# A change to a kernel

A Trainium2 kernel in raw Bass. Each change is traced through the code before it is run; then its result is given, and at the end why.

## The inputs

From the reference program:

~~~python
D_MODEL = 1024
BATCH = 1
SEQ = 512
DEPTH = 2
DEC_BATCH = 8
DEC_SEQ = 4
PAST_LEN = 512
PAGE_SIZE = 128
MIX_WIDTH = D_MODEL
W_A = MIX_WIDTH // 4
W_B = MIX_WIDTH // 4
W_C = MIX_WIDTH // 4
W_D = MIX_WIDTH - W_A - W_B - W_C
A_HEADS = 4
A_HEAD_DIM = W_A // A_HEADS
ROT_DIM = A_HEAD_DIM // 4
ROPE_THETA = 500000.0
IDX_HEADS = 4
IDX_DIM = 32
IDX_ROT_DIM = IDX_DIM // 4
TOPK_MAX = 256
Q_BLOCK = 128
B_HEAD = 64
B_HEADS = W_B // B_HEAD
DECAY_LORA = 32
AAA_LORA = 32
GATE_LORA = 64
B_PROJ = 3 * W_B + DECAY_LORA + AAA_LORA + GATE_LORA
LNX_EPS = 64e-5
C_CONV = 3
D_HEADS = 4
D_BLOCK = W_D // D_HEADS
D_CONV = 4
LRU_C = 8.0
N_EXPERTS = 16
N_GROUPS = 4
EXPERTS_PER_GROUP = N_EXPERTS // N_GROUPS
TOP_K_EXPERTS = 2
D_EXPERT = 256
LN_EPS = 1e-5
DEEPNORM_ALPHA = (2 * DEPTH) ** 0.25
DEEPNORM_BETA = (8 * DEPTH) ** -0.25
A_Q = 0
A_K = A_Q + W_A
A_V = A_K + W_A
A_QI = A_V + W_A
A_KI = A_QI + IDX_HEADS * IDX_DIM
A_WI = A_KI + IDX_DIM
A_END = A_WI + IDX_HEADS
~~~

The reference program's inputs, by name, type and shape:

~~~text
x_prompt: float32 [1, 512, 1024]
x_sample: float32 [8, 4, 1024]
cache_k: float32 [2, 40, 128, 4, 64]
cache_v: float32 [2, 40, 128, 4, 64]
cache_ik: float32 [2, 40, 128, 32]
page_table: int32 [8, 4]
state_rwkv: float32 [2, 8, 4, 64, 64]
state_rwkv_shift: float32 [2, 8, 1, 896]
state_conv_c: float32 [2, 8, 2, 256]
state_conv_d: float32 [2, 8, 3, 256]
state_lru: float32 [2, 8, 256]
w_in: float32 [2, 1024, 3108]
w_out: float32 [2, 1024, 1024]
idx_ln_g: float32 [2, 32]
idx_ln_b: float32 [2, 32]
rwkv_mu: float32 [2, 896]
rwkv_w0: float32 [2, 256]
rwkv_w2: float32 [2, 32, 256]
rwkv_a0: float32 [2, 256]
rwkv_a2: float32 [2, 32, 256]
rwkv_g2: float32 [2, 64, 256]
rwkv_kk: float32 [2, 256]
rwkv_ka: float32 [2, 256]
rwkv_rk: float32 [2, 4, 64]
rwkv_lnx_g: float32 [2, 256]
rwkv_lnx_b: float32 [2, 256]
convc_w: float32 [2, 3, 256]
convd_w: float32 [2, 4, 256]
convd_b: float32 [2, 256]
lru_gx_w: float32 [2, 4, 64, 64]
lru_gx_b: float32 [2, 256]
lru_ga_w: float32 [2, 4, 64, 64]
lru_ga_b: float32 [2, 256]
lru_lam: float32 [2, 256]
ln1_g: float32 [2, 1024]
ln1_b: float32 [2, 1024]
ln2_g: float32 [2, 1024]
ln2_b: float32 [2, 1024]
w_router: float32 [1024, 16]
router_bias: float32 [16]
moe_w_gate: float32 [2, 16, 1024, 256]
moe_w_up: float32 [2, 16, 1024, 256]
moe_w_down: float32 [2, 16, 256, 1024]
~~~

## The kernel

This version passes the check below. Parts that the changes do not touch are left out, as marked.

~~~python
from contextlib import ExitStack
import numpy as np
import concourse.bass as bass
from concourse import mybir
F32 = mybir.dt.float32
I32 = mybir.dt.int32
ALU = mybir.AluOpType
ACT = mybir.ActivationFunctionType
AX = mybir.AxisListType
DM = 1024
SEQ = 512
DEPTH = 2
DB, DS = 8, 4
# ... lines 14 to 16 left out
NS = DB * DS
T = SEQ + NS
TP = SEQ + 64
P = 128
KC = DM // P
NT = SEQ // P
WA = 256
# ... lines 24 to 26 left out
QUART = ACOLS // 4
# ... lines 28 to 52 left out
    at, out = 0, {}
# ... lines 54 to 57 left out
def counts(names):
    return {name: n + 1 for n, name in enumerate(names.split())}
CONST, CONST_W = offsets([
    ("ident", 128), ("causal", 128), ("ones_head", 128),
    ("near_incl", 128), ("near_t", 64), ("far", 64), ("strict_incl", 128),
# ... lines 63 to 69 stand in the diff
    ("cw", 6), ("dw", 8), ("db", 2), ("gxb", 2), ("gab", 2), ("lam", 2),
    ("shift", 56), ("convc", 32), ("convd", 48), ("lru", 16),
    ("lora", 256), ("gxw", 256), ("gaw", 256), ("idxg", 32), ("idxb", 32),
])
SMALL, SMALL_W = offsets([("shift", 63), ("convc", 36), ("convd", 54), ("lru", 18)])
def constants():
    c = np.zeros((P, CONST_W), np.float32)
    def put(name, a):
        at, w = CONST[name]
        a = np.asarray(a, np.float32)
        c[:a.shape[0], at:at + w] = a.reshape(a.shape[0], w)
# ... lines 81 to 90 left out
    own = (s // DS == t // DS) & (s < NS) & (t < NS)
# ... lines 92 to 108 left out
    for name, half in (("q", 8), ("i", 4)):
# ... lines 110 to 112 left out
        put("sin_" + name, np.sin(ang).reshape(5, P, half).transpose(1, 0, 2))
    reset = np.ones(TP, np.float32)
# ... lines 115 to 117 left out
    put("reset", np.broadcast_to(reset, (P, TP)))
    put("ones", np.ones((P, 1)))
    put("group_order", np.broadcast_to(4.0 - np.arange(4), (P, 4)))
    put("expert_order", np.broadcast_to(16.0 - np.arange(16), (P, 16)))
    e = np.arange(NEXP)
# ... lines 123 to 128 stand in the diff
RW_PE = counts("bar0 ab0 bar1 ab1 kar0 d2_0 d2t_0 d2_1 d2t_1 kar1 d4_0 d4t_0 d4_1 d4t_1 tb0 tb1 d8_0 d8_1 tv0 tv1 "
               "x4_0 x4_1 ta0 ta1 x2_0 x2_1 tk0 tk1 x1_0 x1_1 wv0 wv1 xt_0 xt_1 s_bar ft_0 ft_1 s_t s_kar "
               "z1_0 z1_1 s_d2 z2_0 z2_1 s_z s_wv z3_0 z3_1 s_pp pp0 pp1 gx0 gx1 h0 y0 h1 y1 "
               "h_1 s_rc h_2 h_3 s_m0 s_m1 h_4 h_5 h_6 s_y h_7 y_7 s_t0 s_t1")
RW_DVE = counts("q0 dt0 q1 dt1 km0 d2_0 d2_1 km1 d4_0 d4_1 x8_0 x8_1 x4_0 x4_1 x2_0 x2_1 x1_0 x1_1 s_q s_km z1_0 z1_1 s_x "
# ... lines 134 to 145 stand in the diff
    kr_ready=1, tr_mm=6, tr_copied=6, tr_sample=2, idx_mm=3, relu_done=12, rl_used=12,
    lg_mm=4, lg_taken=4, lg_ready=4, p_exp=4, p_ready=4, pt_mm=16, pt_copied=16, pv_mm=4, ya_copied=4,
    s_prep=1, s_idx_mm=1, s_relu=1, s_sums=1, s_tr_mm=1, s_score=1, selected=1, qb_ready=1,
    s_lg_mm=2, s_lg=2, s_max=2, s_exp=2, s_p=2, s_pt_mm=2, s_pt=2, s_pv_mm=2, s_o=2, s_ot_mm=2, attn_done=1,
# ... lines 150 to 160 left out
def tokens(i):
    return P if i < NT else NS
# ... lines 163 to 169 stand in the diff
    m = Map()
    end = 0
    def region(n):
        nonlocal end
        end += n
        return end - n
    def view(at, *shape):
        n = int(np.prod(shape))
        assert at + n <= ARENA, (at, shape)
        v = arena[:, at:at + n]
        if len(shape) == 1:
            return v
        names = "abcd"[:len(shape)]
# ... lines 183 to 189 stand in the diff
    m.param = lambda name: view(PV0 + PARAM[name][0], PARAM[name][1])
    m.small = lambda name: view(OS0 + SMALL[name][0], SMALL[name][1])
    m.params, m.smalls = view(PV0, PARAM_W), view(OS0, SMALL_W)
    m.w_router, m.router_bias = view(WR0, KC, NEXP), view(WR0 + KC * NEXP, NEXP)
    m.x = view(X0, 5, DM)
# ... lines 195 to 197 left out
    m.ln = view(LN0, 2, DM)
    st = view(SM0, 680)
# ... lines 200 to 203 left out
    m.bn, m.mv, m.std = [view(SM0 + 44, 2, 6), view(SM0 + 666, 2, 6)], [st[:, 56:58], st[:, 58:60]], [st[:, 664:665], st[:, 665:666]]
    m.kist = [view(SM0 + 64 + 5 * k, 5) for k in range(4)]
    m.gsig, m.gsel, m.gates = (view(SM0 + 84 + 80 * k, 5, NEXP) for k in range(3))
    m.g16 = [view(SM0 + 324 + 80 * k, 5, NEXP) for k in range(2)]
    m.g4 = [view(SM0 + 564 + 20 * k, 5, 4) for k in range(4)]
    m.g1 = [view(SM0 + 644 + 5 * k, 5) for k in range(3)]
# ... lines 210 to 215 stand in the diff
    m.bonus, m.gb = m.yT[:, 2:4, :], m.yT[:, 6:8, :]
    FMW = 3 + SEQ + DB * 7
    m.wf = [view(R4 + 1024 * k, KC, P) for k in range(3)]
    fm = [view(R4 + 3072 + FMW * k, FMW) for k in range(4)]
    m.fm_p = [f[:, 0:3 + SEQ] for f in fm]
    m.fm_s = [f[:, 3 + SEQ:FMW].rearrange("p (b t) -> p b t", t=7) for f in fm]
    m.conv, m.tap = view(R4 + 3072 + 4 * FMW + T, T), view(R4 + 3072 + 4 * FMW, T)
    m.za_tanh, m.a_lru, m.gelu = (view(R2 + 2 * T * k, 2, T) for k in range(3))
    m.hs = view(R1, 2, T)
    m.ea, m.en, m.ec, m.aa, m.nkk, m.kf, m.bv = (view(R2 + 2 * TP * k, 2, TP) for k in range(7))
    D0 = R2 + 14 * TP
    m.xc, m.gx, m.za = (view(D0 + 2 * T * k, 2, T) for k in range(3))
# ... lines 228 to 245 left out
    m.TB, m.T = view(XT0 + 1024, 2, DB, CH), view(XT0 + 2048, 8, 2, CH)
    m.D, m.attn0, m.BEt, m.E = ([q[:, :, k, :] for q in m.Q] for k in range(4))
# ... lines 248 to 261 left out
    m.gate, m.y2, m.yc = (view(R4 + 2880 + 2 * T * k, 2, T) for k in range(3))
# ... lines 263 to 265 left out
    m.bias, m.score = ([view(at + a, w) for a, w in zip(m.chain_at, m.chain_w)] for at in (X0 + 6 * T, R1 + 7 * TP))
# ... lines 267 to 275 left out
    m.s_lg, m.s_pT = ([view(R4 + at + w * k, w) for k in range(2)] for at, w in ((0, T), (2 * T, PAST)))
# ... lines 277 to 285 left out
    m.before, m.all1 = view(YT0, P), view(YT0 + P, P)
# ... lines 287 to 298 left out
        ps = ctx.enter_context(nc.psum_tensor("ps", [P, 8, 512], F32))
# ... lines 300 to 451 left out
    mul, add = ALU.mult, ALU.add
# ... lines 453 to 549 left out
def tensor_program(pe, s, m, ps):
# ... lines 551 to 590 left out
    def columns(l, *chunks):
        for n in chunks:
            pe.wait_ge((s["wf0_in"], s["wf1_in"], s["wf2_in"])[n % 3], nth(l, f"wf{n % 3}_in", 16 * (n // 3 + 1)))
            if n >= 2:
                pe.wait_ge(s["fm_copied"], nth(l, "fm_copied", n - 1))
            for c in range(KC):
                for h in range(2):
                    mm = pe.matmul(ps[:, 2 + 2 * h + n % 2, 0:HALF], m.wf[n % 3][:, c, :],
                                   m.xT[:, c, h * HALF:h * HALF + HALF], start=c == 0, stop=c == KC - 1)
            mm.then_inc(s["fm_mm"], 1)
# ... lines 601 to 611 left out
    def indexer(l, i):
        if i < 3:
            pe.wait_ge(s["relu_done"], nth(l, "relu_done", 4 * (3 - i)))
        else:
            pe.wait_ge(s["job_out"], nth(l, "job_out", 4))
# ... lines 617 to 642 left out
    def product(l, job, lhsT, rhs):
        if job >= 2:
            pe.wait_ge(s["job_out"], nth(l, "job_out", job - 1))
        width, b = rhs.shape[1], 6 - 6 * (job % 2)
        pe.matmul(ps[:, b, :], lhsT, rhs[:, 0:SEQ], start=True, stop=True)
        pe.matmul(ps[:, b + 1, 0:width - SEQ], lhsT, rhs[:, SEQ:width], start=True, stop=True).then_inc(s["job_mm"], 1)
    def loras(l):
        pe.wait_ge(s["lora_act"], nth(l, "lora_act", 1))
        pe.wait_ge(s["s_relu"], nth(l, "s_relu", 1))
# ... lines 652 to 671 stand in the diff
        else:
            row_projection(l)
        pe.wait_ge(s["const_in"], 64)
        pe.wait_ge(s["params_in"], nth(l, "params_in", 16))
        columns(l, 0, 1)
        head_transposes(l, 0)
        head_transposes(l, 3)
        columns(l, 2)
# ... lines 680 to 682 left out
        columns(l, 3)
        indexer(l, 2)
        columns(l, 4)
# ... lines 686 to 697 stand in the diff
        eye = m.const("eye")
        def v(name):
# ... lines 700 to 702 left out
        def diagonal(out, lhsT, rhs, start=True, stop=True, check=False):
            for h in range(2):
                q = slice(64 * h, 64 * h + 64)
                mm = pe.matmul(out[q], lhsT[q], rhs[q], start=start, stop=stop, skip_group_check=check)
# ... lines 707 to 713 left out
        def wide(bank, lhsT, rhs):
            for k in range(8):
                n = P * (k % 4)
                mm = diagonal(ps[:, bank + k // 4, n:n + P], lhsT(k), rhs(k))
            return mm
        def square(bank, lhsT, rhs):
            for k in range(8):
                mm = diagonal(ps[:, bank, CH * k:CH * k + CH], lhsT[:, k, :], rhs[:, k, :])
            return mm
        def turn(bank, t, g):
            for k in range(8):
                mm = diagonal(ps[:, bank, CH * k:CH * k + CH], cut(t, g, k), eye)
            return mm
# ... lines 727 to 733 stand in the diff
                mm = diagonal(ps[:, 4 + g, CH * k:CH * k + CH], cut(AE, g, k), cut(m.BE, g, k))
            mm.then_inc(s["rw_mm"], 1)
# ... lines 736 to 891 left out
    def y_sums(l, src):
        for p in range(2):
            pe.matmul(ps[:, 4 + p, :], m.const("ones_head"), src[:, p, 0:SEQ], start=True, stop=True)
        for p in range(2):
            mm = pe.matmul(ps[:, 6, NS * p:NS * p + NS], m.const("ones_head"), src[:, p, SEQ:T], start=True, stop=True)
        return mm
# ... lines 898 to 902 left out
    def prompt_attention(l):
# ... lines 904 to 936 left out
        y_sums(l, m.yb).then_inc(s["yn_mm"], 1)
        y_gates(l, (7, 3), slice(0, SEQ))
        logits(0)
# ... lines 940 to 946 stand in the diff
        output(0)
        logits(3)
# ... lines 949 to 954 stand in the diff
        bias = m.bias[3]
        for g in range(2):
# ... lines 957 to 960 left out
            for j in range(4):
                for p in range(2):
                    pe.matmul(ps[32 * j:32 * j + 32, a, :], m.QB[:, p, 4 * g + j, :], m.K[g][:, p, j, :],
                              start=p == 0, stop=False, skip_group_check=True)
            pe.matmul(ps[:, a, :], spread[0:NS, P * g:P * g + P], bias[0:NS, 0:PAST], start=False, stop=True,
                      skip_group_check=True)
# ... lines 967 to 971 left out
    def sample_attention(l):
        for g in range(2):
# ... lines 974 to 979 left out
            pe.transpose(ps[0:NS, 5, 0:P], m.s_lg[g][:, PAST:T], ident).then_inc(s["s_pt_mm"], 1)
# ... lines 981 to 983 left out
            for c in range(NPAGE):
                for j in range(4):
                    pe.matmul(ps[32 * j:32 * j + 32, 6 + g, 0:WA], m.s_pT[g][:, P * c + 32 * j:P * c + 32 * j + 32],
                              m.V[g][:, j, c, :], start=c == 0, stop=False, skip_group_check=True)
            for j in range(4):
                mm = pe.matmul(ps[32 * j:32 * j + 32, 6 + g, 0:WA], m.s_pTn[g][0:NS, 32 * j:32 * j + 32],
                               m.A[0:NS, NT, 512:512 + WA], start=False, stop=True, skip_group_check=True)
# ... lines 991 to 996 stand in the diff
    def transposes_of_x(l, first, k, i):
        n = tokens(i)
# ... lines 999 to 1046 left out
    def experts(l):
# ... lines 1048 to 1050 left out
        for d in range(1, 6):
            mm = pe.matmul(ps[:, 6, NEXP * d:6 * NEXP], m.all1, flat[:, 0:NEXP * (6 - d)], start=False, stop=d == 5,
                           skip_group_check=True)
# ... lines 1054 to 1062 left out
        def gate_and_up(n):
            k = n % 2
            shared, own = 4 * (n // 3), 4 * (n // 3) + 1 + n % 3
# ... lines 1066 to 1069 left out
            for c in range(KC):
                for q, i in groups_of(shared, own):
                    mm = pe.matmul(ps[q, 3 + k, :], m.xgT[:, c, q], m.w_gu[HOME[i]][:, c, :], start=c == 0, stop=c == KC - 1,
                                   skip_group_check=True)
            mm.then_inc(s["gu_mm"], 1)
        def down(n):
# ... lines 1076 to 1078 left out
            shared, own = 4 * (n // 3), 4 * (n // 3) + 1 + n % 3
# ... lines 1080 to 1150 left out
def scalar_program(act, s, m, ps, din, dout):
    def copy(out, in_):
        return act.activation(out, in_, ACT.Copy)
    def seqs(ap):
        return ap.rearrange("p (b t) -> p b t", t=DS)
    def projections(l):
# ... lines 1157 to 1163 left out
        for j in range(4):
            ins = copy(m.A[0:NS, NT, QUART * j:QUART * j + QUART], ps[32 * j:32 * j + 32, 0, 0:QUART])
        ins.then_inc(s["rows_copied"], 1)
        act.wait_ge(s["ki_var"], nth(l, "ki_var", 1))
        act.activation(m.kist[1], m.kist[1], ACT.Sqrt, bias=m.const("eps")[:, 0:1], scale=1.0 / 32).then_inc(s["ki_std"], 1)
# ... lines 1169 to 1171 left out
        act.activation(m.Z[64:128, 6, :], m.Z[64:128, 6, :], ACT.Sigmoid).then_inc(s["lora_act"], 1)
# ... lines 1173 to 1178 left out
        for p in range(2):
            job(l, 2 + p, m.aa[:, p, :], ACT.Sigmoid, TP, m.param("a0")[:, p:p + 1])
        relus(l, 3)
        act.wait_ge(s["cum_ready"], nth(l, "cum_ready", 1))
        act.activation(m.ea, m.ea, ACT.Exp, scale=-DECAY)
        act.activation(m.ec, m.en, ACT.Exp, scale=-DECAY)
        act.activation(m.en, m.en, ACT.Exp, scale=DECAY).then_inc(s["exps_ready"], 1)
        columns(l, 3)
        relus(l, 2)
        columns(l, 4)
# ... lines 1189 to 1206 stand in the diff
        act.wait_ge(s["dz_ready"], nth(l, "dz_ready", 1))
        for p in range(2):
            act.activation(m.za_tanh[:, p, :], m.za[:, p, :], ACT.Tanh, scale=m.lam[6][:, p:p + 1])
        for p in range(2):
            act.activation(m.a_lru[:, p, :], m.za[:, p, :], ACT.Exp, scale=m.minus_lam[:, p:p + 1])
        act.drain()
        act.activation(m.za, m.a_lru, ACT.Square).then_inc(s["d_tanh"], 1)
        columns(l, 13)
        act.wait_ge(s["gelu_in"], nth(l, "gelu_in", 1))
        act.activation(m.gelu, m.gelu, ACT.Tanh, scale=GELU_C).then_inc(s["gelu_tanh"], 1)
        columns(l, 14)
        act.wait_ge(s["om_ready"], nth(l, "om_ready", 1))
        act.activation(m.za, m.za, ACT.Sqrt).then_inc(s["om_sqrt"], 1)
        columns(l, 15, 16)
    def row_half(l, k, h, i):
        a, w = ((0, 512), (512, ACOLS - 512))[h]
        act.wait_ge(s["rows_mm"], nth(l, "rows_mm", k + 1))
        copy(m.A[:, i, a:a + w], ps[:, k % 2, 0:w]).then_inc(s["rows_copied"], 1)
# ... lines 1225 to 1239 left out
    def columns(l, *chunks):
        shift = m.small("shift").rearrange("p (n c) -> p n c", c=9)
        for n in chunks:
            act.wait_ge(s["fm_mm"], nth(l, "fm_mm", n + 1))
            first, second = ps[:, 2 + n % 2, 0:HALF], ps[:, 4 + n % 2, 0:HALF]
            if n in GATES:
                gb = m.gb[:, GATES[n], :]
                copy(gb[:, 0:HALF], first)
                copy(gb[:, HALF:T], second).then_inc(s["fm_copied"], 1)
                continue
            if n >= 15:
                act.wait_ge(s["fc_used"], nth(l, "fc_used", 1))
            elif n >= 4:
                act.wait_ge(s["fm_used"], nth(l, "fm_used", n - 3))
            sample = seqs(second[:, SEQ - HALF:HALF])
            if n < 7:
                z = MIXED[n]
                copy(shift[:, z, 0:1], second[:, SEQ - HALF - 1:SEQ - HALF])
                copy(shift[:, z, 1:9], sample[:, :, DS - 1])
                act.activation(m.Z[:, z, 0:HALF], first, ACT.Copy, scale=m.rest[:, z:z + 1])
                act.activation(m.Z[:, z, HALF:T], second, ACT.Copy, scale=m.rest[:, z:z + 1])
            copy(m.fm_p[n % 4][:, 3:3 + HALF], first)
            copy(m.fm_p[n % 4][:, 3 + HALF:3 + SEQ], second[:, 0:SEQ - HALF])
            copy(m.fm_s[n % 4][:, :, 3:7], sample).then_inc(s["fm_copied"], 1)
    def softplus_steps(l):
        act.wait_ge(s["lam_abs"], nth(l, "lam_abs", 1))
        act.activation(m.lam[1], m.lam[0], ACT.Exp, scale=-1.0).then_inc(s["lam_exp"], 1)
        act.wait_ge(s["lam_sum"], nth(l, "lam_sum", 1))
        act.activation(m.lam[3], m.lam[2], ACT.Ln).then_inc(s["lam_log"], 1)
    def job(l, j, out, func, width, bias=None):
        act.wait_ge(s["job_mm"], nth(l, "job_mm", j + 1))
        b = 6 - 6 * (j % 2)
        for o, i in ((out[:, 0:SEQ], ps[:, b, :]), (out[:, SEQ:width], ps[:, b + 1, 0:width - SEQ])):
            ins = copy(o, i) if func == ACT.Copy else act.activation(o, i, func) if bias is None else \
                act.activation(o, i, func, bias=bias)
        ins.then_inc(s["job_out"], 1)
    def rwkv(l):
# ... lines 1277 to 1308 left out
        copy(m.sT.rearrange("p a k n -> p (a k n)"), ps[:, 5, :]).then_inc(s["rw_a"], 1)
        mm("s_wv")
        copy(m.sWV.rearrange("p k n -> p (k n)"), ps[:, 5, 0:P]).then_inc(s["rw_a"], 1)
        for g in range(2):
            mm(f"pp{g}")
            copy(m.PP[g][:, 4:8].rearrange("p k a n -> p (k a n)"), ps[:, 2 * g + 1, :]).then_inc(s["rw_a"], 1)
# ... lines 1315 to 1320 left out
        copy(m.yb[:, :, SEQ:T], ps[:, 7, 0:P].rearrange("p (q t) -> p q t", q=2)[:, :, 0:NS]).then_inc(s["rw_a"], 1)
        mm("y_7")
        read(1).then_inc(s["rw_a"], 1)
    def y_norm(l):
        act.wait_ge(s["fc_used"], nth(l, "fc_used", 2))
        act.wait_ge(s["yn_mm"], nth(l, "yn_mm", 2))
        for p in range(2):
            ins = copy(m.gate[:, p, 0:SEQ], ps[:, (7, 3)[p], :])
# ... lines 1329 to 1338 stand in the diff
        dst = [m.qT[:, 0, :], m.qT[:, 1, :], m.kT[:, 0, :], m.kT[:, 1, :], m.qiT, m.kiT]
        for b in range(first, first + 3):
            act.wait_ge(s["tr_mm"], nth(l, "tr_mm", b + 1))
            act.activation(dst[b][:, 0:SEQ], ps[:, (6, 7, 0)[b % 3], :], ACT.Copy, scale=0.125 if b < 2 else 1.0)\
                .then_inc(s["tr_copied"], 1)
        for b in range(first, first + 3):
            ins = act.activation(dst[b][:, SEQ:T], ps[:, 1, NS * b:NS * b + NS], ACT.Copy, scale=0.125 if b < 2 else 1.0)
        ins.then_inc(s["tr_sample"], 1)
# ... lines 1347 to 1356 left out
    def sample_indexer(l):
# ... lines 1358 to 1360 left out
        for j, bank in enumerate((7, 0, 1, 6)):
            act.activation(dots[:, :, j, :], ps[:, bank, 0:P].rearrange("p (c n) -> p c n", n=16), ACT.Relu, scale=32 ** -0.5)
            ins = act.activation(m.relu_n[0:NS, j, :], ps[0:NS, bank, P:P + NS], ACT.Relu, scale=32 ** -0.5)
        ins.then_inc(s["s_relu"], 1)
    def sample_scores(l):
        act.wait_ge(s["s_tr_mm"], nth(l, "s_tr_mm", 1))
        copy(m.score[3][0:NS, 0:PAST], ps[0:NS, 0, :]).then_inc(s["s_score"], 1)
    def attention(l):
        def exps(i):
            act.wait_ge(s["lg_ready"], nth(l, "lg_ready", i + 1))
            for h in range(4):
                x = m.lg[i][:, h, :]
                ins = act.activation(x, x, ACT.Exp, bias=m.nmax[i][:, h:h + 1], accum_out=m.ssum[i][:, h:h + 1])
            ins.then_inc(s["p_exp"], 1)
        def turned(i):
            for h in range(4):
                act.wait_ge(s["pt_mm"], nth(l, "pt_mm", 4 * i + h + 1))
                copy(m.pT[i % 2][:, h, 0:P * (i + 1)], ps[:, 4 + h % 2, 0:P * (i + 1)]).then_inc(s["pt_copied"], 1)
# ... lines 1379 to 1390 left out
        for g in range(2):
            act.wait_ge(s["s_lg_mm"], nth(l, "s_lg_mm", g + 1))
            copy(m.s_lg[g][:, 0:PAST], ps[:, 2 - 2 * g, :])
            copy(m.s_lg[g][:, PAST:T], ps[:, 3 - 2 * g, 0:NS]).then_inc(s["s_lg"], 1)
# ... lines 1395 to 1402 left out
        for g in range(2):
            act.wait_ge(s["s_pt_mm"], nth(l, "s_pt_mm", g + 1))
            copy(m.s_pT[g], ps[:, 4, :])
            copy(m.s_pTn[g][0:NS, :], ps[0:NS, 5, 0:P]).then_inc(s["s_pt"], 1)
        for g in range(2):
            act.wait_ge(s["s_pv_mm"], nth(l, "s_pv_mm", g + 1))
            copy(m.s_o[g], ps[:, 6 + g, 0:WA]).then_inc(s["s_o"], 1)
        act.wait_ge(s["s_ot_mm"], nth(l, "s_ot_mm", 2))
        for p in range(2):
            for h in range(2):
                q, head = slice(64 * h, 64 * h + 64), DS * (2 * p + h)
                turned_back = ps[q, 2:4, P * p:P * p + P].rearrange("p g (j n) -> p g j n", j=4)
                ins = copy(m.yT[q, p, SEQ:T].rearrange("p (g j t) -> p g j t", g=2, t=DS), turned_back[:, :, :, head:head + DS])
        ins.then_inc(s["attn_done"], 1)
# ... lines 1417 to 1421 left out
    def columns_of_x(l, first, k, i):
# ... lines 1423 to 1425 left out
        for c in range(KC // 2 if first + k == 4 else KC):
            ins = act.activation(m.xT[:, c, P * i:P * i + n], ps[:, 4 + c // 4, n * (c % 4):n * (c % 4) + n], ACT.Identity,
                                 bias=m.lnc[:, 1, c:c + 1], scale=m.lnc[:, 0, c:c + 1])
        ins.then_inc(s["xt_copied"], 1)
    def mixed_norm(l):
# ... lines 1431 to 1433 left out
        for j in range(4):
            ins = copy(m.mix_s[0:NS, WA * j:WA * j + WA], ps[32 * j:32 * j + 32, 6, 0:WA])
        ins.then_inc(s["mix_copied"], 1)
# ... lines 1437 to 1439 left out
    def experts(l):
        act.wait_ge(s["router_mm"], nth(l, "router_mm", 1))
        act.activation(m.gsig[:, 0:NT, :], ps[:, 7, 0:NT * NEXP].rearrange("p (i e) -> p i e", e=NEXP), ACT.Sigmoid)
        act.activation(m.gsig[0:NS, NT, :], ps[0:NS, 7, NT * NEXP:5 * NEXP], ACT.Sigmoid).then_inc(s["router_sig"], 1)
        def columns_of_rows(e, k):
            act.wait_ge(s["xgt_mm"], nth(l, "xgt_mm", e * 2 + (k + 1)))
            act.wait_ge(s["gu_mm"], nth(l, "gu_mm", e * 2 + k))
            copy(m.xgT.rearrange("p (h c) n -> p h (c n)", h=2), ps[:, 0:2, :]).then_inc(s["xgt_copied"], 1)
# ... lines 1448 to 1451 left out
        def rows_back(e, k):
            act.wait_ge((s["y0_stored"], s["y1_stored"])[k], nth(l, f"y{k}_stored", e * 16))
            act.wait_ge(s["down_mm"], nth(l, "down_mm", e * 2 + (k + 1)))
            copy(m.y[k][:, 0:512], ps[:, 5, :]).then_inc(s["y_copied_a"], 1)
# ... lines 1456 to 1510 left out
def vector_program(dve, s, m, ps):
    tt, ts, stt = dve.tensor_tensor, dve.tensor_scalar, dve.scalar_tensor_tensor
    mul, add, sub = ALU.mult, ALU.add, ALU.subtract
# ... lines 1514 to 1516 left out
    def softplus(l):
        L = m.lam
        stt(L[0], m.param("lam"), -1.0, m.param("lam"), mul, ALU.max).then_inc(s["lam_abs"], 1)
# ... lines 1520 to 1523 left out
        dve.wait_ge(s["lam_exp"], nth(l, "lam_exp", 1))
        ts(L[2], L[1], 1.0, None, add).then_inc(s["lam_sum"], 1)
        dve.wait_ge(s["lam_log"], nth(l, "lam_log", 1))
# ... lines 1527 to 1589 left out
    def taps(out, src, w, first, bias=None):
# ... lines 1591 to 1595 left out
        for k in range(1, n):
            dve.drain()
            ins = stt(out, at(k), w[k], out, mul, add)
        return ins
    def mix(l, *chunks):
        mu = m.param("mu")
        shift = m.param("shift").rearrange("p (n b) -> p n b", b=DB)
        for n in chunks:
# ... lines 1604 to 1609 left out
            stt(zs, fs[:, :, 2:6], mu[:, z:z + 1], zs, mul, add).then_inc(s["fm_used"], 1)
    def key_squares(l):
# ... lines 1612 to 1616 left out
        tt(m.bv, m.nkk, m.nkk, mul).then_inc(s["kk_in"], 1)
    def decays(l):
        dve.wait_ge(s["job_out"], nth(l, "job_out", 2))
# ... lines 1620 to 1622 left out
        tt(m.ea, m.en, m.ea, sub).then_inc(s["cum_ready"], 1)
    def key_rates(l):
        dve.wait_ge(s["job_out"], nth(l, "job_out", 4))
        for p in range(2):
            ts(m.kf[:, p, :], m.aa[:, p, :], m.param("ka")[:, p:p + 1], m.omka[:, p:p + 1], mul, add)
        dve.drain()
        tt(m.kf, m.kf, m.Z[:, 2:4, :], mul)
    def bonus(l):
        dve.drain()
# ... lines 1632 to 1648 stand in the diff
        convd = m.param("convd").rearrange("p (j b t) -> p j b t", j=2, b=DB)
        tail = m.small("convd").rearrange("p (j c) -> p j c", j=2)
        dw, db = m.param("dw"), m.param("db")
# ... lines 1652 to 1657 left out
        taps(m.xc[:, j, 0:SEQ], m.fm_p[xb], w, 0, db[:, j:j + 1])
        taps(seqs(m.xc[:, j, SEQ:T]), m.fm_s[xb], w, 0, db[:, j:j + 1]).then_inc(s["conv_done"], 1)
        dve.tensor_copy(tail[:, j, 0:3], m.fm_p[xb][:, SEQ:3 + SEQ])
        dve.tensor_copy(tail[:, j, 3:27].rearrange("p (b t) -> p b t", t=3), m.fm_s[xb][:, :, 4:7]).then_inc(s["fm_used"], 2)
# ... lines 1662 to 1668 stand in the diff
        stt(m.za, m.za, 1.0, m.za_tanh, add, mul).then_inc(s["om_ready"], 1)
        dve.wait_ge(s["gelu_tanh"], nth(l, "gelu_tanh", 1))
        stt(m.gelu, m.gelu, 1.0, m.gb, add, mul)
        dve.drain()
    def lru(l):
        dve.wait_ge(s["om_sqrt"], nth(l, "om_sqrt", 1))
        tt(m.gx, m.gx, m.za, mul)
        dve.drain()
        us, as_ = m.gx[:, :, SEQ:T].rearrange("p q (b t) -> p q b t", t=DS), m.a_lru[:, :, SEQ:T].rearrange("p q (b t) -> p q b t", t=DS)
# ... lines 1678 to 1692 left out
    def columns(l):
        dve.wait_ge(s["rows_mm"], nth(l, "rows_mm", 2 * NT + 1))
        dve.memset(m.Z[:, :, T:TP], 0.0)
        dve.wait_ge(s["fc_used"], nth(l, "fc_used", 0))
        for f in m.fm_p:
            dve.memset(f[:, 0:3], 0.0)
        rounds = iter(range(17))
        def select_rounds(n):
            for _ in range(n):
                selection_round(next(rounds))
        mix(l, 0, 1)
        split_queries(l)
        mix(l, 2)
        key_squares(l)
        sample_sums(l)
        decays(l)
        scores(l, 3)
        key_rates(l)
        mix(l, 3)
        scores(l, 2)
        mix(l, 4)
        scores(l, 1)
        bonus(l)
        mix(l, 5)
        block_queries(l)
# ... lines 1718 to 1728 stand in the diff
        lru_input(l)
        select_rounds(1)
        lru(l)
        dve.drain().then_inc(s["small_ready"], 1)
    def chunk_inputs(l):
        tt(m.AR[:, 0], m.nkk, m.ea, mul)
        tt(m.BE, m.bv, m.en, mul)
# ... lines 1736 to 1741 left out
    def rwkv(l):
# ... lines 1743 to 1751 left out
        def tile(bank, w=CH, n=8):
            return ps[:, bank, 0:n * w].rearrange("p (k n) -> p k n", n=w)
        quarters = iter(range(4 * 10, 4 * 16))
# ... lines 1755 to 1757 left out
        def first(g):
            mm(f"bar{g}")
            for j in range(2):
                k = slice(4 * j, 4 * j + 4)
                mask(m.Q[g][:, k, 0:2], tile(2 * g + j, P, 4), "near_incl")
                ins = mask(m.E[g][:, k], tile(2 * g + j, P, 4)[:, :, 0:CH], "far")
            ins.then_inc(s["rw_v"], 1)
            mm(f"ab{g}")
            mask(m.DT[g], tile(4 + g), "near_t").then_inc(s["rw_v"], 1)
        def keys(g):
            mm(f"kar{g}")
            for j in range(2):
                ins = mask(m.KM[g][:, 4 * j:4 * j + 4], tile((6, 4)[g] + j, P, 4), "strict_incl")
            ins.then_inc(s["rw_v"], 1)
# ... lines 1772 to 1805 left out
        two = eye.unsqueeze(1).broadcast_to([P, 2, CH])
# ... lines 1807 to 1820 left out
        for g in range(2):
            mm(f"gx{g}")
            for j in range(2):
# ... lines 1824 to 1827 left out
                ins = tt(m.RCx[g][:, k].rearrange("p (c q) t -> p c q t", q=2), x[:, :, 0:CH].rearrange("p (c q) t -> p c q t", q=2),
                         RC[:, n:n + 2], add)
            ins.then_inc(s["rw_v"], 1)
# ... lines 1831 to 1858 left out
        def spread(p):
            own = m.const("s_rows").unsqueeze(2).broadcast_to([P, DB, CH])
# ... lines 1861 to 1863 left out
            tt(m.VEb[p], m.sT[:, 2, p, :].unsqueeze(1).broadcast_to([P, DB, CH]), own, mul).then_inc(s["rw_v"], 1)
# ... lines 1865 to 1877 left out
    def y_centred(l):
# ... lines 1879 to 1881 left out
        for p in range(2):
            stt(m.yc[:, p, 0:SEQ], ps[:, 4 + p, :], -1.0 / 64, m.yb[:, p, 0:SEQ], mul, add)
# ... lines 1884 to 1895 stand in the diff
    def y_out(l):
        dve.drain()
        tt(m.yc, m.yc, m.bonus, add)
        dve.drain()
        tt(m.yT[:, 2:4, :], m.yc, m.gate, mul).then_inc(s["rw_done"], 1)
    def split_queries(l):
        dve.drain()
        dve.wait_ge(s["tr_sample"], nth(l, "tr_sample", 2))
        for j in range(4):
            for h in range(4):
                src = m.qiT[32 * h:32 * h + 32, SEQ:T].rearrange("p (g j t) -> p g j t", g=2, t=DS)
                dve.tensor_copy(m.QI[32 * j:32 * j + 32, :, h, :], src[:, :, j, :])
        dve.drain().then_inc(s["s_prep"], 1)
    def sample_sums(l):
        dve.wait_ge(s["s_relu"], nth(l, "s_relu", 1))
        R = m.relu[0].rearrange("p (c n) -> p c n", c=4)
        tt(R, R, m.WB.rearrange("p b h t -> p (b h t)").unsqueeze(1).broadcast_to([P, 4, P]), mul)
        dve.drain()
        R = m.relu[0].rearrange("p (c h t) -> p c h t", h=4, t=DS)
        S4 = m.sums.rearrange("p c (b t) -> p (c b) t", t=DS)
        tt(S4, R[:, :, 0, :], R[:, :, 1, :], add)
        for h in (2, 3):
            dve.drain()
            ins = tt(S4, S4, R[:, :, h, :], add)
        ins.then_inc(s["s_sums"], 1)
# ... lines 1921 to 1928 left out
    def scores(l, i):
        w, c = P * (i + 1), 3 - i
        for h in range(4):
# ... lines 1932 to 1934 left out
            if h:
                ins = stt(m.score[c], m.relu[h % 2][:, 0:w], wi, m.score[c], mul, add)
            else:
                ins = ts(m.score[c], m.relu[0][:, 0:w], wi, None, mul)
            ins.then_inc(s["rl_used"], 1)
# ... lines 1940 to 1987 left out
    def attention(l):
        def masked(i):
            w = P * (i + 1)
            x = m.lg[i]
            bias = m.bias[3 - i] if i else m.const("causal")
            dve.wait_ge(s["lg_mm"], nth(l, "lg_mm", i + 1))
            if i < 2:
                ins = tt(x.rearrange("p (a b) n -> p a b n", b=2),
                         ps[:, 2 * i:2 * i + 2, 0:2 * w].rearrange("p b (a n) -> p a b n", n=w),
                         bias.unsqueeze(1).unsqueeze(1).broadcast_to([P, 2, 2, w]), add)
            else:
                ins = tt(x, ps[:, 0:4, 0:w], bias.unsqueeze(1).broadcast_to([P, 4, w]), add)
            ins.then_inc(s["lg_taken"], 1)
            dve.drain()
            dve.tensor_reduce(m.nmax[i], x, AX.X, ALU.max, negate=True).then_inc(s["lg_ready"], 1)
        def normed(i):
# ... lines 2004 to 2006 left out
            dve.reciprocal(m.rsum[i], m.ssum[i])
            dve.drain()
            tt(x, x, m.rsum[i].unsqueeze(2).broadcast_to([P, 4, w]), mul).then_inc(s["p_ready"], 1)
        y_centred(l)
        for i in range(3):
# ... lines 2012 to 2021 stand in the diff
        y_scaled(l)
        y_out(l)
        for g in range(2):
            dve.wait_ge(s["s_exp"], nth(l, "s_exp", g + 1))
            dve.reciprocal(m.rsum[g][:, 0:1], m.ssum[g][:, 0:1])
            dve.drain()
            ts(m.s_lg[g], m.s_lg[g], m.rsum[g][:, 0:1], None, mul).then_inc(s["s_p"], 1)
# ... lines 2029 to 2039 left out
    def scale(l, first, k, i):
        n = tokens(i)
        rate(l, first, k, i)
        ts(m.x[0:n, i, :], m.x[0:n, i, :], m.mv[k % 2][0:n, 0:1], m.std[k % 2][0:n], sub, mul).then_inc(s["ln_mid"], 1)
# ... lines 2044 to 2051 left out
    def mixed_norm(l):
# ... lines 2053 to 2077 left out
        for c in range(KC // 2, KC):
            ins = ts(m.xT[:, c, P * i:P * i + P], ps[:, 5, P * (c % 4):P * (c % 4) + P], m.lnc[:, 0, c:c + 1],
                     m.lnc[:, 1, c:c + 1], mul, add)
        ins.then_inc(s["xt_late"], 1)
# ... lines 2082 to 2095 left out
    def last_norm(l):
        dve.wait_ge(s["ln_in"], nth(l, "ln_in", 64))
        combine(l, 0, 0)
        for i in range(5):
# ... lines 2100 to 2108 left out
            stt(x, x, m.std[i % 2][0:n], m.ln[0:n, 1, :], mul, add).then_inc(s["ln_done"], 1)
# ... lines 2110 to 2217 left out
    def experts(l):
# ... lines 2219 to 2233 left out
        def rows_back(e, k):
            dve.wait_ge((s["y0_stored"], s["y1_stored"])[k], nth(l, f"y{k}_stored", e * 16))
            dve.wait_ge(s["down_mm"], nth(l, "down_mm", e * 2 + (k + 1)))
            dve.tensor_copy(m.y[k][:, 512:DM], ps[:, 6, :]).then_inc(s["y_copied_v"], 1)
# ... lines 2238 to 2284 left out
def kernel(x_prompt, x_sample, cache_k, cache_v, cache_ik, page_table, state_rwkv, state_rwkv_shift,
# ... lines 2286 to 2309 left out
    def put(name, a, rows=slice(0, P)):
        at, w = PARAM[name]
        params[:, rows, at:at + w] = a.reshape(L, -1, w)
# ... lines 2313 to 2369 left out
        at, w = SMALL[name]
# ... lines 2371 to 2385 left out
~~~

## The check

Each version is built for the chip and then run in the instruction-level simulator with its race detector on. The run must end, and the outputs must be finite and agree with the reference within bounds. A version can fail by a data race, a semaphore race, a deadlock, NaN or inf, wrong values, a read of memory that it has not written, or a refusal by the build. The simulator fills memory that was never written with NaN and refuses most reads of bytes that still belong to an earlier tile.

## Change 1, to the kernel above

~~~diff
--- before.py
+++ after.py
@@ -63,7 +63,7 @@
     ("s_strict_incl", 128), ("s_strict_t", 64), ("s_rows", 8), ("s_rows2", 8), ("eye", 64), ("spread", 256),
     ("new_bias", 32), ("cos_q", 40), ("sin_q", 40), ("cos_i", 20), ("sin_i", 20), ("reset", TP),
     ("ones", 1), ("group_order", 4), ("expert_order", 16), ("eps", 2),
-    ("place", 16), ("beyond_cap", 16), ("steps", 4),
+    ("place", 16), ("beyond_cap", 16), ("steps", 4), ("to_heads", 64), ("from_heads", 256),
 ])
 PARAM, PARAM_W = offsets([
     ("mu", 7), ("w0", 2), ("a0", 2), ("kkw", 2), ("ka", 2), ("rk", 2), ("lnxg", 2), ("lnxb", 2),
@@ -123,6 +123,14 @@
     place = np.where(e % 4 == 3, 3 * (e // 4) * P + CAP, (3 * (e // 4) + e % 4) * P)
     put("place", np.broadcast_to(place + 1, (P, NEXP)))
     put("beyond_cap", np.broadcast_to(PASSES * P - CAP - place - 2 * CAP * (e % 4 == 3), (P, NEXP)))
+    to, back = np.zeros((P, 2, 32)), np.zeros((P, 2, P))
+    for q in range(2):
+        for h in range(2):
+            to[64 * h:64 * h + 64, q, 2 * q + h] = 1
+            for j in range(4):
+                back[32 * j + 2 * q + h, q, 64 * h:64 * h + 64] = 1
+    put("to_heads", to)
+    put("from_heads", back)
     put("steps", np.broadcast_to(CAP + P * np.arange(4), (P, 4)))
     put("eps", np.broadcast_to(np.array([1e-5, 64e-5], np.float32), (P, 2)))
     return c
@@ -134,12 +142,15 @@
                 "z2_0 z2_1 s_z z3_0 z3_1 s_pp pp0 pp1 gx0 gx1 t1 t2 s_rc t3 t4 t5 s_w t6 s_u0 t7 s_u1 t8 s_t0 s_t1")
 RW_ACT = counts("d2t_0 d2t_1 d4t_0 d4t_1 tb0 tb1 tv0 tv1 ta0 ta1 tk0 tk1 wv0 wv1 xt_0 xt_1 ft_0 ft_1 s_t s_wv pp0 pp1 "
                 "y0 s_y y1")
+HS_PE = counts("key_sum key_wide bonus_sum bonus_wide out_wide")
+HS_DVE = counts("key_rate key_used bonus_used out_rate out_used")
+HS_ACT = counts("key_root bonus_out")
 PER_LAYER = dict(
     params_in=16, wa0_in=16, wa1_in=16, wf0_in=96, wf1_in=96, wf2_in=80, ln_in=64,
     ik_in=16 * DB * NPAGE, k0_in=8 * DB * NPAGE, k1_in=8 * DB * NPAGE, v0_in=8 * DB * NPAGE, v1_in=8 * DB * NPAGE,
     state_in=32, wout_in=32, **{f"{w}{b}_in": 16 * HOME.count(b) for w in ("gu", "dn") for b in range(5)}, sp0_in=16 * SPARE, sp1_in=16 * SPARE,
     rows_mm=9, rows_copied=9, fm_mm=NCH, fm_copied=NCH, fm_used=11, fc_used=2, rows_ready=1, rows_stored=96, lora_act=1, ki_var=1, ki_std=1,
-    lam_abs=1, lam_exp=1, lam_sum=1, lam_log=1, job_mm=12, job_out=12, conv_done=2, kk_in=1, cum_ready=1, bonus_in=1,
+    lam_abs=1, lam_exp=1, lam_sum=1, lam_log=1, job_mm=8, job_out=8, conv_done=2, kk_in=1, hs_mm=len(HS_PE), hs_v=len(HS_DVE), hs_a=len(HS_ACT), cum_ready=1, bonus_in=1,
     dz_ready=1, d_tanh=1, gate_sq=1, gelu_in=1, gelu_tanh=1, om_ready=1, om_sqrt=1, exps_ready=1,
     rw_in=1, rw_mm=len(RW_PE), rw_v=len(RW_DVE), rw_a=len(RW_ACT),
     yn_in=1, gate_out=1, yn_mm=3, yn_std=1, rw_done=1, state_out=64,
@@ -163,7 +174,7 @@
 def nth(l, name, n):
     return l * PER_LAYER[name] + (n + START.get(name, 0))
 ZEROED = 16 * (BLOCKS // 2 + SPARE // 2)
-ARENA = 52200
+ARENA = 52800
 class Map:
     pass
 def memory(arena):
@@ -183,7 +194,7 @@
         return v.rearrange(f"p ({' '.join(names)}) -> p {' '.join(names)}", **dict(zip(names[1:], shape[1:])))
     C0, WR0, X0, A0 = region(CONST_W), region(KC * NEXP + NEXP), region(5 * DM), region(5 * ACOLS)
     PV0, YT0, LN0, OS0, XT0 = region(PARAM_W), region(8 * T), region(2 * DM), region(SMALL_W), region(8 * T)
-    SM0, R1, R2, R4 = region(688), region(8 * DM), region(12288), region(13 * 512)
+    SM0, R1, R2, R4, NR0 = region(688), region(8 * DM), region(12288), region(13 * 512), region(288)
     assert end <= ARENA, end
     m.consts = view(C0, CONST_W)
     m.const = lambda name: view(C0 + CONST[name][0], CONST[name][1])
@@ -210,6 +221,7 @@
     m.lnc = view(SM0 + 484, 2, KC)
     m.omka, m.turn = st[:, 660:662], st[:, 678:679]
     m.rest = view(SM0 + 680, 7)
+    m.narrow = [view(NR0 + 144 * k, 144) for k in range(2)]
     m.wa, m.wout = view(R1, KC, ACOLS), [view(at, KC // 2, DM) for at in (R2, R1)]
     m.Z = view(R1, 7, TP)
     m.yb = m.yT[:, 0:2, :]
@@ -652,20 +664,40 @@
         for a, rows in enumerate((slice(0, 32), slice(32, 64))):
             for p in range(2):
                 product(l, 2 * a + p, m.param("lora")[rows, 128 * p:128 * p + 128], m.Z[rows, 6, :])
+    def head_sums(bank, src, w):
+        for p in range(2):
+            for j in range(4):
+                mm = pe.matmul(ps[32 * j:32 * j + 32, bank, 0:w], m.const("to_heads")[:, 32 * p:32 * p + 32],
+                               src[:, p, w * j:w * j + w], start=p == 0, stop=p == 1, skip_group_check=True)
+        return mm
+    def head_values(banks, src, w):
+        for p in range(2):
+            for j in range(4):
+                q = slice(32 * j, 32 * j + 32)
+                mm = pe.matmul(ps[:, banks[j], w * p:w * p + w], m.const("from_heads")[q, P * p:P * p + P], src[q, 0:w],
+                               start=True, stop=True)
+        return mm
     def key_norms(l):
         pe.wait_ge(s["kk_in"], nth(l, "kk_in", 1))
         pe.wait_ge(s["s_score"], nth(l, "s_score", 1))
-        for p in range(2):
-            product(l, 4 + p, m.const("ones_head"), m.bv[:, p, :])
+        pe.wait_ge(s["job_out"], nth(l, "job_out", 4))
+        head_sums(6, m.bv, TP // 4).then_inc(s["hs_mm"], 1)
+    def key_rates(l):
+        pe.wait_ge(s["hs_v"], nth(l, "hs_v", HS_DVE["key_rate"]))
+        head_values((6, 7, 0, 1), m.narrow[0], TP // 4).then_inc(s["hs_mm"], 1)
     def bonuses(l):
         pe.wait_ge(s["bonus_in"], nth(l, "bonus_in", 1))
-        for p in range(2):
-            product(l, 6 + p, m.const("ones_head"), m.bonus[:, p, :])
+        pe.wait_ge(s["hs_v"], nth(l, "hs_v", HS_DVE["key_used"]))
+        head_sums(6, m.bonus, T // 4).then_inc(s["hs_mm"], 1)
+    def bonus_values(l):
+        pe.wait_ge(s["hs_a"], nth(l, "hs_a", HS_ACT["bonus_out"]))
+        head_values((6, 7, 0, 1), m.narrow[1], T // 4).then_inc(s["hs_mm"], 1)
     def lru_gates(l):
         for a, w in enumerate(("gxw", "gaw")):
             for p in range(2):
                 pe.wait_ge(s["conv_done"], nth(l, "conv_done", p + 1))
-                product(l, 8 + 2 * a + p, m.param(w)[:, 128 * p:128 * p + 128], m.xc[:, p, :])
+                pe.wait_ge(s["hs_v"], nth(l, "hs_v", HS_DVE["bonus_used"]))
+                product(l, 4 + 2 * a + p, m.param(w)[:, 128 * p:128 * p + 128], m.xc[:, p, :])
     def projections(l):
         if l:
             row_projection_behind_norm(l)
@@ -686,12 +718,16 @@
         indexer(l, 1)
         columns(l, 5)
         sample_scores(l)
-        columns(l, 6, 7)
+        columns(l, 6)
+        key_norms(l)
+        columns(l, 7)
         columns(l, 8)
-        key_norms(l)
+        key_rates(l)
         columns(l, 9)
         bonuses(l)
-        columns(l, 10, 11)
+        columns(l, 10)
+        bonus_values(l)
+        columns(l, 11)
         lru_gates(l)
         columns(l, 12, 13, 14, 15, 16)
     def rwkv(l):
@@ -727,7 +763,7 @@
         AE = m.AR[:, 0]
         pe.wait_ge(s["rw_in"], nth(l, "rw_in", 1))
         pe.wait_ge(s["fm_copied"], nth(l, "fm_copied", NCH))
-        pe.wait_ge(s["job_out"], nth(l, "job_out", 12))
+        pe.wait_ge(s["job_out"], nth(l, "job_out", 8))
         for g in range(2):
             wide(2 * g, lambda k: cut(m.BE, g, k), lambda k: both(g, k)).then_inc(s["rw_mm"], 1)
             for k in range(8):
@@ -940,7 +976,7 @@
         pe.wait_ge(s["gate_out"], nth(l, "gate_out", 1))
         logits(1)
         pe.wait_ge(s["yn_in"], nth(l, "yn_in", 1))
-        y_sums(l, m.y2)
+        head_sums(4, m.y2, T // 4)
         y_gates(l, (6, 6), slice(SEQ, T))
         logits(2)
         pe.wait_ge(s["yn_std"], nth(l, "yn_std", 1))
@@ -949,6 +985,9 @@
         output(1)
         sample_logits(l)
         output(2)
+        pe.wait_ge(s["s_lg"], nth(l, "s_lg", 2))
+        pe.wait_ge(s["hs_v"], nth(l, "hs_v", HS_DVE["out_rate"]))
+        head_values((0, 1, 2, 3), m.narrow[0], T // 4).then_inc(s["hs_mm"], 1)
         output(3)
     def sample_logits(l):
         spread = m.const("spread")
@@ -991,6 +1030,7 @@
             mm.then_inc(s["s_pv_mm"], 1)
         for g in range(2):
             pe.wait_ge(s["s_o"], nth(l, "s_o", g + 1))
+            pe.wait_ge(s["hs_v"], nth(l, "hs_v", HS_DVE["out_used"]))
             for p in range(2):
                 mm = pe.transpose(ps[:, 2 + g, P * p:P * p + P], m.s_o[g][:, P * p:P * p + P], ident)
             mm.then_inc(s["s_ot_mm"], 1)
@@ -1189,18 +1229,19 @@
         relus(l, 1)
         columns(l, 5)
         sample_scores(l)
-        columns(l, 6, 7)
+        columns(l, 6)
+        act.wait_ge(s["hs_mm"], nth(l, "hs_mm", HS_PE["key_sum"]))
+        act.activation(m.narrow[0], ps[:, 6, 0:TP // 4], ACT.Sqrt).then_inc(s["hs_a"], 1)
+        columns(l, 7)
         columns(l, 8)
-        for p in range(2):
-            job(l, 4 + p, m.bv[:, p, :], ACT.Sqrt, TP)
         columns(l, 9)
-        for p in range(2):
-            job(l, 6 + p, m.bonus[:, p, :], ACT.Copy, T)
+        act.wait_ge(s["hs_mm"], nth(l, "hs_mm", HS_PE["bonus_sum"]))
+        copy(m.narrow[1][:, 0:T // 4], ps[:, 6, 0:T // 4]).then_inc(s["hs_a"], 1)
         columns(l, 10, 11)
         for p in range(2):
-            job(l, 8 + p, m.gx[:, p, :], ACT.Sigmoid, T, m.param("gxb")[:, p:p + 1])
-        for p in range(2):
-            job(l, 10 + p, m.za[:, p, :], ACT.Sigmoid, T, m.param("gab")[:, p:p + 1])
+            job(l, 4 + p, m.gx[:, p, :], ACT.Sigmoid, T, m.param("gxb")[:, p:p + 1])
+        for p in range(2):
+            job(l, 6 + p, m.za[:, p, :], ACT.Sigmoid, T, m.param("gab")[:, p:p + 1])
         act.drain()
         act.activation(m.gelu, m.gb, ACT.Square, scale=0.044715 ** 0.5).then_inc(s["gate_sq"], 1)
         columns(l, 12)
@@ -1329,10 +1370,8 @@
         ins.then_inc(s["gate_out"], 1)
         act.wait_ge(s["yn_mm"], nth(l, "yn_mm", 3))
         copy(m.gate[:, :, SEQ:T], ps[:, 6, 64:64 + 2 * NS].rearrange("p (q t) -> p q t", q=2))
-        for p in range(2):
-            act.activation(m.y2[:, p, 0:SEQ], ps[:, 4 + p, :], ACT.Sqrt, bias=m.const("eps")[:, 1:2], scale=1.0 / 64)
-        act.activation(m.y2[:, :, SEQ:T], ps[:, 6, 0:2 * NS].rearrange("p (q t) -> p q t", q=2), ACT.Sqrt,
-                       bias=m.const("eps")[:, 1:2], scale=1.0 / 64).then_inc(s["yn_std"], 1)
+        act.activation(m.narrow[0][:, 0:T // 4], ps[:, 4, 0:T // 4], ACT.Sqrt, bias=m.const("eps")[:, 1:2], scale=1.0 / 64)\
+            .then_inc(s["yn_std"], 1)
     def head_columns(l, first):
         if first == 0 and l:
             act.wait_ge(s["x_kept"], nth(l, "x_kept", 0))
@@ -1632,17 +1671,28 @@
         for p in range(2):
             stt(m.bonus[:, p, :], m.Z[:, p, 0:T], m.param("rk")[:, p:p + 1], m.kf[:, p, 0:T], mul, mul)
         dve.drain().then_inc(s["bonus_in"], 1)
+    def key_rate(l):
+        dve.wait_ge(s["hs_a"], nth(l, "hs_a", HS_ACT["key_root"]))
+        ts(m.narrow[0], m.narrow[0], 1e-12, None, ALU.max)
+        dve.drain()
+        dve.reciprocal(m.narrow[0], m.narrow[0]).then_inc(s["hs_v"], 1)
+    def head_value(b, w):
+        return ps[:, b, 0:2 * w].rearrange("p (q t) -> p q t", q=2)
     def key_norms(l):
-        dve.wait_ge(s["job_out"], nth(l, "job_out", 6))
-        ts(m.bv, m.bv, 1e-12, None, ALU.max)
-        dve.drain()
-        dve.reciprocal(m.bv, m.bv)
-        dve.drain()
-        stt(m.nkk, m.nkk, -1.0, m.bv, mul, mul)
+        dve.wait_ge(s["hs_mm"], nth(l, "hs_mm", HS_PE["key_wide"]))
+        for j, b in enumerate((6, 7, 0, 1)):
+            nkk = m.nkk[:, :, TP // 4 * j:TP // 4 * (j + 1)]
+            ins = stt(nkk, nkk, -1.0, head_value(b, TP // 4), mul, mul)
+        ins.then_inc(s["hs_v"], 1)
         dve.drain()
         stt(m.bv, m.nkk, -1.0, m.aa, mul, mul)
-        dve.wait_ge(s["job_out"], nth(l, "job_out", 8))
-        tt(m.bonus, m.bonus, m.Z[:, 4:6, 0:T], mul)
+    def bonus_out(l):
+        dve.wait_ge(s["hs_mm"], nth(l, "hs_mm", HS_PE["bonus_wide"]))
+        for j, b in enumerate((6, 7, 0, 1)):
+            own = slice(T // 4 * j, T // 4 * (j + 1))
+            ins = tt(m.bonus[:, :, own], head_value(b, T // 4), m.Z[:, 4:6, own], mul)
+        ins.then_inc(s["hs_v"], 1)
+    def exps(l):
         dve.drain()
         dve.wait_ge(s["exps_ready"], nth(l, "exps_ready", 1))
     def conv_d(l, j):
@@ -1662,7 +1712,7 @@
     def lru_decay(l):
         dve.wait_ge(s["gate_sq"], nth(l, "gate_sq", 1))
         stt(m.gelu, m.gelu, 1.0, m.gb, add, mul).then_inc(s["gelu_in"], 1)
-        dve.wait_ge(s["job_out"], nth(l, "job_out", 12))
+        dve.wait_ge(s["job_out"], nth(l, "job_out", 8))
         tt(m.gx, m.gx, m.xc, mul)
     def lru_input(l):
         dve.wait_ge(s["d_tanh"], nth(l, "d_tanh", 1))
@@ -1718,11 +1768,15 @@
         start_selection(l)
         select_rounds(1)
         mix(l, 6)
-        select_rounds(3)
+        select_rounds(1)
+        key_rate(l)
+        select_rounds(2)
         conv_d(l, 0)
         key_norms(l)
+        exps(l)
         chunk_inputs(l)
         conv_d(l, 1)
+        bonus_out(l)
         select_rounds(4)
         lru_decay(l)
         select_rounds(1)
@@ -1884,12 +1938,16 @@
         stt(m.yc[:, :, SEQ:T], ps[:, 6, 0:2 * NS].rearrange("p (q t) -> p q t", q=2), -1.0 / 64, m.yb[:, :, SEQ:T], mul, add)
         dve.drain()
         tt(m.y2, m.yc, m.yc, mul).then_inc(s["yn_in"], 1)
-    def y_rates(l, p):
+    def y_rates(l):
         dve.wait_ge(s["yn_std"], nth(l, "yn_std", 1))
-        dve.reciprocal(m.y2[:, p, :], m.y2[:, p, :])
+        x = m.narrow[0][:, 0:T // 4]
+        dve.reciprocal(x, x).then_inc(s["hs_v"], 1)
     def y_scaled(l):
-        dve.drain()
-        tt(m.yc, m.yc, m.y2, mul)
+        dve.wait_ge(s["hs_mm"], nth(l, "hs_mm", HS_PE["out_wide"]))
+        for q in range(2):
+            y = m.yc[:, q, :].rearrange("p (j t) -> p j t", j=4)
+            ins = tt(y, y, ps[:, 0:4, T // 4 * q:T // 4 * (q + 1)], mul)
+        ins.then_inc(s["hs_v"], 1)
         dve.drain()
         for p in range(2):
             ts(m.yc[:, p, :], m.yc[:, p, :], m.param("lnxg")[:, p:p + 1], m.param("lnxb")[:, p:p + 1], mul, add)
@@ -2012,10 +2070,9 @@
             masked(i)
         for i in range(3):
             normed(i)
+        y_rates(l)
         masked(3)
-        y_rates(l, 0)
         normed(3)
-        y_rates(l, 1)
         for g in range(2):
             dve.wait_ge(s["s_lg"], nth(l, "s_lg", g + 1))
             dve.tensor_reduce(m.nmax[g][:, 0:1], m.s_lg[g], AX.X, ALU.max, negate=True).then_inc(s["s_max"], 1)
~~~

### Trace

Step 1. Inventory, in diff order.
- Constants: `to_heads` (64 columns) and `from_heads` (256) are added and filled in `constants`.
- Counters: `HS_PE` (5), `HS_DVE` (5), `HS_ACT` (2); new semaphores `hs_mm`, `hs_v`, `hs_a`; `job_mm` and `job_out` go from 12 to 8.
- Memory: `ARENA` 52800, `NR0` of 288 elements, `m.narrow[0..1]` of 144 each.
- TensorE: `head_sums`, `head_values`; `key_norms` now after chunk 6; new `key_rates` and `bonus_values`; LRU products renumbered 4..7; `rwkv` waits `job_out` 8; `head_sums(4, m.y2)` replaces `y_sums`; `head_values((0, 1, 2, 3))` before `output(3)`; an `out_used` wait.
- ScalarE: Sqrt into `narrow[0]`, copy into `narrow[1]`, Sqrt of bank 4 into `narrow[0]`.
- VectorE: `key_rate`, a rewritten `key_norms`, `bonus_out`, `exps`, moved `y_rates`, `y_scaled` reading PSUM.

Step 2. Space, in bytes. CONST_W: 2083 + 320 = 2403. The other regions are 144, 5120, 5·932 = 4660, 1027 (parameters), 4352, 2048, 171, 4352, 688, 8192, 12288, 6656 and 288. The sum is 52389 elements if `offsets` adds plain widths and `ACOLS` is `A_END`, 209556 bytes, below 52800. The arena itself is 52800·4 = 211200 bytes per partition; the limit is about 212,800. It fits with about 1,600 bytes over, unless unseen SBUF tensors need more.

Step 3. Do the matrices give the right sums? `to[64h.., q, 2q+h] = 1`, and `head_sums` with p selects columns 32p..32p+31, so row 32j + 2p + h gets the sum over head (p, h) for token block j. Rows 4..31 of each quadrant get zero. `back[32j+2q+h, q, 64h..]` spreads that row over 64 partitions. Widths: TP = 576, so w = 144; T = 544, so w = 136. The last block j = 3 covers 432..575 and 408..543: nothing is missed.

Step 4. Accumulation flags in `head_sums`. p = 0 writes quadrants 0..3 of one bank with start, then p = 1 accumulates. Could the start of j = 1 clear the bits of j = 0? The Trainium skill's PSUM page limits the cleared zero region to the bank times the quadrants written, and each j owns one quadrant. The partial sums survive.

Step 5. `head_values`: lhsT and rhs both start at partition 32j, K = 32, M = 128, output `ps[:, banks[j], w*p:w*p+w]`. Starts 0, 32, 64, 96 are legal row tiles. Two row tiles of one tiling mode may not write one bank and quadrant together; the four j use four banks, and p = 1 returns to a bank with the same row tile. The second start clears bits, not the data of p = 0. 2·144 = 288 columns fit a bank.

Step 6. Are the unused rows harmless? Key: sqrt(0) = 0, max 1e-12, reciprocal 1e12, times weight 0 gives 0, finite. Bonus: zeros. Output: sqrt(eps), reciprocal finite. All 144 or 136 columns and 128 rows of `narrow` are written before being read.

Step 7. Semaphore counts per layer. `hs_mm`: `key_norms`, `key_rates`, `bonuses`, `bonus_values`, prompt attention, five in the order of `HS_PE`. `hs_v`: `key_rate`, `key_norms`, `bonus_out`, `y_rates`, `y_scaled`, five. `hs_a`: two. Each is raised by one engine. `job_mm` and `job_out`: loras 0..3, LRU 4..7, total 8; `lru_decay` waits 8, `rwkv` waits 8, and the parities 4→6/7, 5→0/1 match `job`.

Step 8. Banks in the projections. Bank 6 at `key_sum`: PE waits `s_score` and `job_out` 4. ScalarE raises `s_score` after `relus(l, 1)` on its FIFO, so index reads and job reads have ended. `key_wide` into 6, 7, 0, 1 waits `key_rate`, which follows `key_root`, the only read of bank 6. `bonus_sum` waits `key_used`, the increment of the last of four VectorE reads. `bonus_wide` waits `bonus_out` of `hs_a`. The LRU products wait `bonus_used`. Columns use banks 2 to 5. No pair is left unordered.

Step 9. Deadlock in the projections? PE after chunk 6 needs `kk_in` (VectorE after `mix(l, 2)`), `s_score` and `job_out` 4, all earlier. ScalarE then takes `key_sum`, Sqrt, chunks 7, 8, 9. VectorE `key_rate` follows `mix(l, 6)`, which needs only chunk 6. PE `key_rates` after chunk 8 is thereby met. `bonuses` after chunk 9 waits `key_used`, and VectorE runs `conv_d(l, 0)` first. Which chunk does that need? The wait lines are left out; `fm_used` rises by 2 per call after seven mixes, and chunk n waits n − 3, so chunk 11 waits 8 and chunk 12 waits 9. The first call thus releases chunks 7 and 8, both issued before `bonuses`. ScalarE reaches chunk 9 on `fm_used` 6. Next, `bonus_values` after chunk 10 needs the ScalarE copy that stands before chunk 10, and `conv_d(l, 1)`, releasing 9 and 10, comes before `bonus_out`. The chain advances to `lru_gates`.

Step 10. VectorE operands. `stt(nkk, nkk, -1.0, head_value(...))` and the two `tt` each have one PSUM input. `nkk` is complete before `stt(m.bv, ...)` by the drain; `exps` drains before `chunk_inputs`. `bonus_out` now follows `chunk_inputs`; its `m.Z[:, 4:6]` holds values the mix wrote. The remaining `chunk_inputs` lines are left out, and nothing printed overwrites those rows. `m.bonus` was last read by PE under `bonus_sum`, before `bonus_wide`.

Step 11. `narrow` reuse. ScalarE rewrites `narrow[0]` after `yn_mm` 3, a PE increment issued after `key_wide`; TensorE matmuls complete in order. The next layer's Sqrt waits `key_sum`, behind `out_wide`. `narrow[1]` is rewritten after the next `bonus_sum`, behind `bonus_wide`. Both are ordered.

Step 12. Attention. `head_sums(4, m.y2)` waits `yn_in`, so VectorE's reads of banks 4 and 5 have ended; the Sqrt reads bank 4 after `yn_mm` 3 from `y_gates`, issued later. PE waits `yn_std` before `output(0)` uses bank 4. `y_rates` stands before `masked(3)`, and its `yn_std` depends on nothing later.

Step 13. Banks 0 to 3 at `out_wide`. The last users are the sample logits; `s_lg` 2 closes ScalarE's reads, and `out_rate` closes the reciprocal. Does ScalarE reach the `s_lg` copies without `output(3)`? If `turned(3)` preceded them, PE would wait for ever. The call order around those copies is left out, so no cycle is shown; PE issues `sample_logits` before `output(2)`, which fits copies ahead of `turned(3)`. VectorE waits `out_wide` in `y_scaled` only after both `s_max`, so PE's need of `p_ready` 4 was served by `normed(3)`. The sample transposes into banks 2 and 3 wait `out_used`; banks 4 to 7 serve the steps between.

Step 14. `y_scaled`: `ps[:, 0:4, 136q:136q+136]` is [128, 4, 136], matching `yc[:, q]` split into four blocks. Bank j holds block j, column half q holds pair q. The drain after it protects the `ts` calls. ScalarE's gate copy precedes the `yn_std` increment, so `y_out` still sees it.

Step 15. Weighing. No fault follows from the printed lines. The riskiest new access is the write of banks 0 to 3 before `output(3)`, closed for races by `pe.wait_ge(s["s_lg"], nth(l, "s_lg", 2))`; the remaining doubt is the unseen ScalarE order, with the arena's small margin behind it. The forecast is a pass.

Verdict before the run: it passes the check (chance of passing: 80 in 100).

### Result

The version passed the check. It also gave the right result on a Trainium2 chip.

## Why change 1 passed

A near version was refused by the build:

~~~text
AssertionError: scalar_tensor_tensor: in0 lowers to [[52800, 128], [144, 2], [576, 2], [1, 144]], which has 3 free dimensions of more than one element; the compiler back end takes at most two besides the partition dimension (contiguous dimensions merge: slice or rearrange the operand so that they do, or issue one scalar_tensor_tensor per outer index) (the compiler back end: "ScalarTensorTensor instruction requires 2D or 3D inputs")
  line 333, in _: vector_program(dve, s, m, ps)
  line 2334, in vector_program: columns(l)
  line 1776, in columns: key_norms(l)
  line 1687, in key_norms: ins = stt(nkk, nkk, -1.0, wide_values(b, TP // 4, 2), mul, mul)
~~~

From that version to this one:

~~~diff
--- before.py
+++ after.py
@@ -1677,13 +1677,11 @@
         dve.drain()
         dve.reciprocal(m.narrow[0], m.narrow[0]).then_inc(s["hs_v"], 1)
-    def quarters(x, w, j, n):
-        return x[:, :, w * j:w * (j + n)].rearrange("p q (j t) -> p j q t", t=w)
-    def wide_values(b, w, n):
-        return ps[:, b:b + n, 0:2 * w].rearrange("p b (q t) -> p b q t", q=2)
+    def head_value(b, w):
+        return ps[:, b, 0:2 * w].rearrange("p (q t) -> p q t", q=2)
     def key_norms(l):
         dve.wait_ge(s["hs_mm"], nth(l, "hs_mm", HS_PE["key_wide"]))
-        for b, j in ((6, 0), (0, 2)):
-            nkk = quarters(m.nkk, TP // 4, j, 2)
-            ins = stt(nkk, nkk, -1.0, wide_values(b, TP // 4, 2), mul, mul)
+        for j, b in enumerate((6, 7, 0, 1)):
+            nkk = m.nkk[:, :, TP // 4 * j:TP // 4 * (j + 1)]
+            ins = stt(nkk, nkk, -1.0, head_value(b, TP // 4), mul, mul)
         ins.then_inc(s["hs_v"], 1)
         dve.drain()
@@ -1691,6 +1689,7 @@
     def bonus_out(l):
         dve.wait_ge(s["hs_mm"], nth(l, "hs_mm", HS_PE["bonus_wide"]))
-        for b, j in ((6, 0), (0, 2)):
-            ins = tt(quarters(m.bonus, T // 4, j, 2), wide_values(b, T // 4, 2), quarters(m.Z[:, 4:6, 0:T], T // 4, j, 2), mul)
+        for j, b in enumerate((6, 7, 0, 1)):
+            own = slice(T // 4 * j, T // 4 * (j + 1))
+            ins = tt(m.bonus[:, :, own], head_value(b, T // 4), m.Z[:, 4:6, own], mul)
         ins.then_inc(s["hs_v"], 1)
     def exps(l):
@@ -1946,5 +1945,8 @@
     def y_scaled(l):
         dve.wait_ge(s["hs_mm"], nth(l, "hs_mm", HS_PE["out_wide"]))
-        tt(quarters(m.yc, T // 4, 0, 4), quarters(m.yc, T // 4, 0, 4), wide_values(0, T // 4, 4), mul).then_inc(s["hs_v"], 1)
+        for q in range(2):
+            y = m.yc[:, q, :].rearrange("p (j t) -> p j t", j=4)
+            ins = tt(y, y, ps[:, 0:4, T // 4 * q:T // 4 * (q + 1)], mul)
+        ins.then_inc(s["hs_v"], 1)
         dve.drain()
         for p in range(2):
~~~

The place most easily broken is the operand shape of `stt(nkk, nkk, -1.0, head_value(b, TP // 4), mul, mul)`. The deciding rule comes from the message: a `scalar_tensor_tensor` operand may have at most two free dimensions of more than one element besides the partition, after contiguous ones merge.

In the near version `quarters(m.nkk, TP // 4, j, 2)` took two token blocks of both head pairs at once. It lowered to `[144, 2], [576, 2], [1, 144]`: three free dimensions. Block step 144 and pair step 576 do not merge, so the build refused it at the first such call in `key_norms`.

Here the loop `for j, b in enumerate((6, 7, 0, 1))` issues one instruction per block. `nkk` is then `[576, 2], [1, 144]`, and `head_value` takes 288 adjacent columns of one bank, which merge to one dimension.

`bonus_out` and `y_scaled` were split too. They use `tt`, the message does not name them, and the near forms were not run. The passing `masked` gives `tt` a `p a b n` operand, three free dimensions for i = 1, so the message's limit is not shown to bind there.

Among the waits that order the new PSUM traffic are those on `key_rate`, `key_used`, `bonus_used` and `out_used`, on `bonus_out` of `hs_a` and on `s_lg` 2; `out_rate` orders the reciprocal in `narrow[0]`, which is SBUF.

The trace in hindsight. The forecast was right. No step's conclusion is false, but step 2 mixes units: its terms, 52389 and 52800 count four-byte elements, not bytes, so "209556 bytes, below 52800" should compare 209556 with 211200 bytes. Step 2's sum recounts to 52389, and its margin is about 1,600 bytes.

The gap is step 10: it counted PSUM inputs of `stt` and `tt` but never the free dimensions, the one limit that a near form broke. Steps 4, 5, 7, 8 and 12 close the accumulation, row-tile, counting and bank risks mostly with printed lines and the skill page's rules.

Step 9 rests on left-out lines for which chunks `conv_d` reads and releases, and step 13 on the left-out ScalarE order around the `s_lg` copies. Step 2 assumes `ACOLS` and no further tensors. The result settles all three: the build fits and no deadlock occurs.

To carry over. When a change hands `scalar_tensor_tensor` a sliced or rearranged operand, write out its step and count pairs, merge the contiguous ones, and check that at most two free dimensions remain besides the partition.
